# A change to a kernel

A Trainium2 kernel in raw Bass. Each change is traced through the code before it is run; then its result is given, and at the end why.

## The inputs

From the reference program:

~~~python
D_MODEL = 1024
BATCH = 1
SEQ = 256
DEPTH = 2
HEAD_DIM = 64
SWA_Q_HEADS = 8
SWA_KV_HEADS = 2
SWA_WINDOW = 128
SB_HEADS = 8
SB_Q_BLOCK = 128
MOBA_HEADS = 8
MOBA_BLOCK = 256
MOBA_TOPK = 3
MOBA_Q_CHUNK = 16
BRANCH_WIDTH = 512
N_BRANCHES = 3
D_FF = 2816
CONV_WIDTH = 3
ROPE_THETA = 10000.0
RMS_EPS = 1e-6
IN_SIZES = (
    SWA_Q_HEADS * HEAD_DIM, SWA_KV_HEADS * HEAD_DIM, SWA_KV_HEADS * HEAD_DIM,
    SB_HEADS * HEAD_DIM, SB_HEADS * HEAD_DIM, SB_HEADS * HEAD_DIM,
    MOBA_HEADS * HEAD_DIM, MOBA_HEADS * HEAD_DIM, MOBA_HEADS * HEAD_DIM,
    N_BRANCHES * D_MODEL,
)
D_IN = sum(IN_SIZES)
CHUNK = 64
Q_BLOCK = 128
ROPE_BASE = 10000.0
LN_EPS = 1e-5
NEG = -1e30
RET_HEADS = 4
RET_DIM = 64
RET_W = RET_HEADS * RET_DIM
MLA_HEADS = 8
MLA_NOPE = 64
MLA_ROPE = 32
MLA_V = 64
MLA_Q_RANK = 256
MLA_KV_RANK = 128
MLA_W = MLA_HEADS * MLA_V
MLSTM_HEADS = 4
MLSTM_DIM = 64
MLSTM_W = MLSTM_HEADS * MLSTM_DIM
MLSTM_CONV = 4
MIX_W = RET_W + MLA_W + MLSTM_W
TOP_K = 2
def setup_inputs(seed=0):
    out = dict(first_inputs(seed))
    for name, value in second_inputs(seed + 1).items():
        if name != "x":
            out[name + "_2"] = value
    return out
def setup_inputs(seed=0):
    import zlib
    import numpy as np
    out = dict(_drawn_inputs(seed))
    spreads = {}
    factors = {'norm_mix': 2.988,
     'sinks': 4.243,
     'conv_b': 4.336,
     'ret_gn_w_2': 27.938,
     'mla_q_norm_w_2': 8.0,
     'mla_kv_norm_w_2': 8.0,
     'mlstm_conv_b_2': 7.128,
     'mlstm_b_i_2': 24.879,
     'mlstm_gn_w_2': 32.802,
     'ln1_w_2': 3.454,
     'ln1_b_2': 3.196,
     'ln2_w_2': 3.613,
     'ln2_b_2': 3.276}
    for name, (base, spread) in spreads.items():
        noise = np.random.default_rng([zlib.crc32(name.encode()), seed]).standard_normal(out[name].shape)
        drawn = base * np.exp(spread * noise) if base else spread * noise
        out[name] = jnp.asarray(drawn.astype(out[name].dtype))
    for name, factor in factors.items():
        out[name] = (out[name] * factor).astype(out[name].dtype)
    return out
~~~

## The kernel

This version passes the check below. Parts that the changes do not touch are left out, as marked.

~~~python
import itertools
from contextlib import ExitStack, contextmanager
import numpy as np
import concourse.bass as bass
from concourse import mybir
F32 = mybir.dt.float32
F32R = mybir.dt.float32r
I32 = mybir.dt.int32
ALU = mybir.AluOpType
ACT = mybir.ActivationFunctionType
AX = mybir.AxisListType
P = 128
S = 256
TT = S // P
# ... lines 15 to 17 left out
DH = 64
# ... lines 19 to 22 left out
RAW = 6
# ... lines 24 to 26 left out
FF_SUBS = D_FF // 256
EXP_STEPS = D_EXP // 512
A_LAYER = 15 + 18 + 6 + 3 * FF_SUBS
# ... lines 30 to 33 left out
class Waits:
# ... lines 35 to 43 left out
    def next(self, sem, n=1):
        return self._count(sem.name, n, FREE_AT_START.get(sem.name, 0))
# ... lines 46 to 54 left out
    def repeat(self, count, per, end=lambda: None):
        before, turns, chunk, rings = dict(self.passed), dict(self.turns), self.chunk, self.rings
        with self.engine.Fori(0, count) as i:
# ... lines 58 to 60 left out
            if per.get("chunks"):
                self.rings = i * (per["chunks"] // RAW) + rings
# ... lines 63 to 68 left out
        for name, n in per.items():
            if name == "chunks":
                if type(count) is int:
                    self.chunk = chunk + count * n
                else:
                    self.rings = count * (n // RAW) + rings
            elif type(count) is int:
# ... lines 76 to 78 left out
    def take(self):
        c, self.chunk = self.chunk, self.chunk + 1
        return c % RAW, self.rings + c // RAW, self.rings * RAW + c
# ... lines 82 to 87 left out
SHARED_TABLES = [("ident", P), ("rot64", P), ("cos64", S), ("sin64", S)]
A_TABLES, A_COLS = table_columns(SHARED_TABLES + [
    ("band", S), ("causal", S), ("before01", 3 * P), ("before", 3 * P), ("tri", P), ("ones", P)])
B_TABLES, B_COLS = table_columns(SHARED_TABLES + [
# ... lines 92 to 101 left out
QA, KA, QB, KB, QC, KC, A_TILES = 0, 4, 5, 9, 13, 17, 21
class Memory:
    def __init__(self, nc, ctx):
        def sb(name, shape, dt=F32):
            return ctx.enter_context(nc.sbuf_tensor(name, shape, dt))
        def sem(name):
            return ctx.enter_context(nc.semaphore(name))
        with nc.sbuf_tensor("raw", [P, RAW, CH], F32) as raw:
            self.raw = raw
        self.w_lo = sb("w_lo", [P, RAW, CH], F32R)
        self.w_hi = sb("w_hi", [P, RAW, CH], F32R)
# ... lines 113 to 117 left out
        self.nat = sb("nat", [P, TT, D])
        self.arena = sb("arena", [P, 7680])
# ... lines 120 to 123 left out
        self.small = sb("small", [P, 256])
        self.units = sb("units", [P, COUNT + 1], I32)
        self.places = sb("places", [P, 2 * TT], I32)
        self.token_rows = nc.dram_tensor("token_rows", (UNITS * P, D), F32, kind="Internal").ap()
        self.unit_rows = nc.dram_tensor("unit_rows", (UNITS * P, D), F32, kind="Internal").ap()
        self.zeros = sb("zeros", [P, P], F32R)
        self.bank = [ctx.enter_context(nc.psum_tensor(f"bank{i}", [P, 512], F32))[:] for i in range(8)]
        self.raw_full = [sem(f"raw_full{i}") for i in range(RAW)]
        self.hi_ready = sem("hi_ready")
        self.lo_ready = sem("lo_ready")
        self.w_used = sem("w_used")
        self.to_act = [sem(f"to_act{i}") for i in range(8)]
        self.to_dve = [sem(f"to_dve{i}") for i in range(8)]
        self.free = [sem(f"bank_free{i}") for i in range(8)]
# ... lines 138 to 150 left out
        self.nat_ready = sem("nat_ready")
        self.act_hi = sem("act_hi")
        self.hT_ready = sem("hT_ready")
        self.x_ready = sem("x_ready")
# ... lines 155 to 160 stand in the diff
        self.exped = sem("exped")
        self.probs_ready = sem("probs_ready")
        self.probs_turned = sem("probs_turned")
        self.pt_ready = sem("pt_ready")
# ... lines 165 to 212 left out
    def tab(self, tables, name, a=0, b=None):
        lo, hi = tables[name]
        return self.tables[:, lo + a:hi if b is None else lo + b]
class Engine:
    def __init__(self, nc, mem, engine, isa, before=None):
        self.nc, self.m, self.eng, self.isa = nc, mem, engine, isa
        self.w = before.w if before else Waits(engine)
class Tensor(Engine):
    def __init__(self, nc, mem, engine, isa, before=None):
# ... lines 222 to 224 left out
    def bank(self, b):
        if b in self.known:
            self.known.remove(b)
        else:
            self.eng.wait_ge(self.m.free[b], self.w.reuse(self.m.free[b]))
        return self.m.bank[b]
    def chunk(self):
        slot, _, number = self.w.take()
# ... lines 233 to 244 left out
    def turned(self, outs, w, width, x, kt, n=S, col=0, m=P, ks=None):
        hi, lo = (a[:, 0:kt * width].rearrange("p (k c) -> p k c", k=kt) for a in w)
        for g, out in enumerate(outs):
            for k in range(*(ks or (0, kt))):
                c = slice(col + g * m, col + (g + 1) * m)
                xs = tuple(a[:, 0:n] for a in self.tile(x, k))
                last = self.three(out, (hi[:, k, c], lo[:, k, c]), xs, k == 0 and (g == 0 or ks is None), k == kt - 1)
# ... lines 252 to 261 left out
    def zero(self, b):
        bank, zeros = self.bank(b), self.m.zeros[:]
# ... lines 264 to 266 left out
    def used(self, last):
        last.then_inc(self.m.w_used, 1)
    def stay_warm(self, n=WARM):
        bank, zeros = self.bank(0), self.m.zeros[:]
        for _ in range(n):
            self.isa.matmul(bank, zeros, zeros.unsqueeze(1).to_broadcast([P, 4, P]), start=True, stop=True)
        self.known.add(0)
    def opening(self):
        bank, zeros = self.bank(0), self.m.zeros[:]
        for _ in range(WARM):
            last = self.isa.matmul(bank, zeros, zeros.unsqueeze(1).to_broadcast([P, 4, P]), start=True, stop=True)
        last.then_inc(self.m.free[0], 1)
    def turn_x(self, ident):
        m = self.m
        for half in range(2):
# ... lines 282 to 296 left out
        bank = self.bank(b)
# ... lines 298 to 301 left out
    def turn_rows(self, src, banks, ident, tiles=KT):
# ... lines 303 to 309 left out
    def rotate(self, src, b, rot, n):
        m = self.m
        self.eng.wait_ge(m.kq_copied, self.w.next(m.kq_copied))
        bank = self.bank(b)
        last = self.isa.matmul(bank[:, 0:n * S], rot, src, start=True, stop=True)
        last.then_inc(m.to_dve[b], 1)
    def scores(self, b, parts):
        bank = self.bank(b)
# ... lines 318 to 325 left out
        bank = self.bank(b)
# ... lines 327 to 388 left out
class Scalar(Engine):
    def settle(self):
        self.eng.drain()
    def split(self, n=1):
        m = self.m
        for _ in range(n):
            slot, loads, _ = self.w.take()
# ... lines 396 to 399 left out
        for half in halves:
# ... lines 401 to 407 left out
    def high_turned(self, banks, hi, scales=None, tiles=range(KT)):
        m = self.m
        for j, b in enumerate(banks):
            self.eng.wait_ge(m.to_act[b], self.w.next(m.to_act[b]))
            for k in range(2 * j, min(2 * j + 2, len(tiles))):
                at = (k % 2) * S
                last = self.isa.activation(hi[:, tiles[k], :], m.bank[b][:, at:at + S], ACT.Copy,
                                           scale=1.0 if scales is None else scales[:, k:k + 1])
            last.then_inc(m.act_hi, 1)
    def copy_out(self, b, pairs, to=None):
        m = self.m
        for dst, src, *scale in pairs:
            last = self.isa.activation(dst, src, ACT.Copy, scale=scale[0] if scale else 1.0)
        last.then_inc(m.free[b] if to is None else to, 1)
        if to is not None:
            self.eng.drain().then_inc(m.free[b], 1)
# ... lines 424 to 457 left out
class Vector(Engine):
    def settle(self):
        self.eng.drain()
    def split(self, n=1):
        m = self.m
        for _ in range(n):
            slot, _, number = self.w.take()
            self.eng.wait_ge(m.hi_ready, number + 1)
            self.isa.tensor_tensor(m.w_lo[:, slot, :], m.raw[:, slot, :], m.w_hi[:, slot, :].bitcast(F32),
                                   ALU.subtract).then_inc(m.lo_ready, 1)
    def low_half(self, half, banks, hi, lo, scales=None):
        self.low_turned(banks, hi, lo, scales, range(4 * half, 4 * half + 4))
    def low_turned(self, banks, hi, lo, scales=None, tiles=range(KT)):
        m = self.m
        for j, b in enumerate(banks):
            self.eng.wait_ge(m.act_hi, self.w.next(m.act_hi))
            for k in range(2 * j, min(2 * j + 2, len(tiles))):
                at = (k % 2) * S
                src = m.bank[b][:, at:at + S]
                h = hi[:, tiles[k], :].bitcast(F32)
                if scales is None:
                    last = self.isa.tensor_tensor(lo[:, tiles[k], :], src, h, ALU.subtract)
                else:
                    last = self.isa.scalar_tensor_tensor(lo[:, tiles[k], :], src, scales[:, k:k + 1], h,
                                                         ALU.mult, ALU.subtract)
            last.then_inc(m.free[b], 1)
# ... lines 484 to 492 left out
    def roped(self, b, tile, n, cos, sin, scratch=None):
        m = self.m
        self.settle()
        self.eng.wait_ge(m.to_dve[b], self.w.next(m.to_dve[b]))
        dst = m.arena[:, tile * S:(tile + n) * S].rearrange("p (n s) -> p n s", n=n)
        rot = m.bank[b][:, 0:n * S].rearrange("p (n s) -> p n s", n=n)
        tmp = m.probs[:, 0:2, 0:S] if scratch is None else scratch.rearrange("p (n s) -> p n s", s=S)
        tmp = tmp[:, 0:n, :]
        c = cos.unsqueeze(1).to_broadcast([P, n, S])
        s = sin.unsqueeze(1).to_broadcast([P, n, S])
        self.isa.tensor_tensor(dst, dst, c, ALU.mult)
# ... lines 504 to 509 stand in the diff
        self.settle()
        self.eng.wait_ge(m.to_dve[b], self.w.next(m.to_dve[b]))
        self.eng.wait_ge(m.probs_turned, self.w.reuse(m.probs_turned))
        self.isa.memset(m.small[:, 10:11], 0.0)
        for t, a, e, mk in ((0, 0, P, mask[:, P:S]), (1, P, 384, mask)):
            i = 2 * hh + t
            last = self.isa.tensor_tensor_reduce(m.probs[:, hh, a:e], m.bank[b][:, a:e], mk, self.scale, first(h),
                                                 ALU.add, ALU.max, m.small[:, 16 + i:17 + i])
        last.then_inc(m.free[b], 1)
    def subtrahends(self, pair, mask, scale, sink=None, banks=4):
        m = self.m
        self.scale = scale
        first = 4 * (pair % 2)
        for hh in (2 * pair, 2 * pair + 1):
            self.maxima(hh, mask, lambda h: NEG if sink is None else sink[:, h:h + 1], banks)
        self.settle()
        maxi = m.small[:, 16 + first:20 + first]
        if sink is not None:
            by_token = [a.rearrange("p (h t) -> p h t", t=TT) for a in (m.small[:, 48 + first:52 + first], maxi)]
            for t in range(TT):
                self.isa.tensor_tensor(by_token[0][:, :, t], sink[:, 2 * pair:2 * pair + 2], by_token[1][:, :, t],
                                       ALU.subtract)
        self.isa.tensor_scalar(m.small[:, 24 + first:28 + first], maxi, -1.0, None, ALU.mult)
        self.eng.drain().then_inc(m.negm, 1)
    def divided(self, pair, sink=None):
# ... lines 535 to 538 left out
        if sink is not None:
# ... lines 540 to 549 left out
    def softmax_heads(self, tile0, mask, scale, sink=None):
        def subtrahends(pair):
            self.subtrahends(pair, mask, scale, sink)
# ... lines 553 to 565 left out
    def oT_low(self, pair, tile0, out=(6, 7)):
# ... lines 567 to 569 left out
        self.isa.tensor_tensor(m.oT_lo[:, tile0 + pair, :], m.bank[b][:, 0:S],
                               m.oT_hi[:, tile0 + pair, :].bitcast(F32), ALU.subtract).then_inc(m.free[b], 1)
# ... lines 572 to 578 left out
        for which in range(2):
# ... lines 580 to 604 left out
        for h in range(8):
            a = m.probs[:, h % 4, :]
            self.eng.wait_ge(m.n_ready, self.w.next(m.n_ready))
            self.isa.tensor_tensor(a, a, before, ALU.mult).then_inc(m.lom_ready, 1)
# ... lines 609 to 617 stand in the diff
A_V = A_TILES * S
A_VW = P + 512 + 512
NORM_MIX, NORM_FFN, CONV, SINKS, A_PARAMS = 0, 8, 16, 16 + 16 * FF_SUBS, 24 + 16 * FF_SUBS
def a_tile(m, i, n=1):
    return m.arena[:, i * S:(i + n) * S]
def a_v(m, t, a, b):
    return m.arena[:, A_V + t * A_VW + a:A_V + t * A_VW + b]
# ... lines 625 to 631 stand in the diff
            self.turn_half(m.x, 0, (0, 1), ident)
        self.two_by_halves([self.bank(b) for _, _, b in STICK_IN[0:2]], m.x, (2, 3), ident)
        self.spread_roots(0, ident)
# ... lines 635 to 641 stand in the diff
                        a_tile(m, KA)[(h % 2) * DH:(h % 2 + 1) * DH, :])],
            lambda h: [a_v(m, t, (h % 2) * DH, (h % 2 + 1) * DH) for t in range(TT)], ident,
            itertools.chain(self.unit(2), self.unit(3)))
        self.eng.wait_ge(m.roped, w.next(m.roped, 4))
        self.eng.wait_ge(m.copied, w.next(m.copied, 2))
        self.softmax_beside(
            lambda h: [(a_tile(m, QC + h // 2)[(h % 2) * DH:(h % 2 + 1) * DH, :],
                        a_tile(m, KC + h // 2)[(h % 2) * DH:(h % 2 + 1) * DH, :])],
            lambda h: [a_v(m, t, P + 512 + h * DH, P + 512 + (h + 1) * DH) for t in range(TT)], ident,
            itertools.chain(self.unit(0), self.unit(1)))
        for part, _ in enumerate(self.unit(4, 0)):
            if part == 3:
                self.eng.wait_ge(m.oT_ready, w.next(m.oT_ready))
        for part, _ in enumerate(self.unit(5, 4)):
            if part == 1:
                self.eng.wait_ge(m.nat_ready, w.next(m.nat_ready))
                self.turn_half(m.nat, 0, (0, 1), ident)
# ... lines 659 to 661 left out
    def two_by_halves(self, banks, src, turn_banks, ident, roots=None):
# ... lines 663 to 665 left out
        for i, bank in enumerate(banks):
            chunks.append(self.chunk())
            self.turned([bank[:, 0:S], bank[:, S:2 * S]], chunks[i], S, hT, KT, ks=(0, 4))
            if i == 0:
                self.eng.wait_ge(m.x_half, self.w.next(m.x_half))
                self.turn_half(src, 1, turn_banks, ident)
        self.coming = {4, 6}
        for i, (bank, c) in enumerate(zip(banks, chunks)):
            if i and roots is not None:
                self.spread_roots(roots, ident)
            self.used(self.turned([bank[:, 0:S], bank[:, S:2 * S]], c, S, hT, KT, ks=(4, KT)))
    def project_halves(self, ident):
        m = self.m
        merged = (m.oT_hi, m.oT_lo)
        for half in range(2):
            banks = [self.bank(4 + 2 * half), self.bank(5 + 2 * half)]
            for k0, kt in ((0, 4), (4, 2), (6, 2)):
                c = self.chunk()
                if half == 0 and k0 == 0:
# ... lines 685 to 687 left out
                    self.turn_half(m.nat, 1, (2, 3), ident)
# ... lines 689 to 705 left out
        last = self.rows([m.bank[4], m.bank[5]], c, D, hid, 2, 0, total, opened=j > 0)
# ... lines 707 to 724 left out
    def inputs(self, job):
        m, hT = self.m, (self.m.hT_hi, self.m.hT_lo)
        kind, _, b = job
        if kind == "rows":
# ... lines 729 to 732 left out
        bank, c = self.bank(b), self.chunk()
        if kind == "turned":
            last = self.turned([bank[:, 0:S], bank[:, S:2 * S]], c, S, hT, KT)
        else:
            self.turned([bank[:, 0:S]], c, S, hT, KT)
# ... lines 738 to 744 stand in the diff
            bank = self.bank(h % 4)
            self.isa.matmul(bank[:, 0:S], k[:, 0:P], q, start=True, stop=False, skip_group_check=True)
            self.isa.matmul(bank[:, S:S + P], k[:, P:S], q[:, P:S], start=False, stop=False,
                            skip_group_check=True).then_inc(m.to_act[h % 4], 1)
        def sums(h):
            bank, lom = m.bank[h % 4], m.probs[:, h % 4, :]
            tri, ones = m.tab(A_TABLES, "tri"), m.tab(A_TABLES, "ones")
            self.eng.wait_ge(m.lom_ready, self.w.next(m.lom_ready))
            self.isa.matmul(bank[:, 0:S], tri, lom[:, 0:S], start=False, stop=False, skip_group_check=True)
            self.isa.matmul(bank[:, P:S], ones, lom[:, S:S + P], start=False, stop=False, skip_group_check=True)
            self.isa.matmul(bank[:, S:S + P], tri, lom[:, S:S + P], start=False, stop=True,
# ... lines 756 to 792 stand in the diff
        m = self.m
        gates = [self.bank(base), self.bank(base + 1)]
        for half in range(2):
            c = self.chunk()
# ... lines 797 to 821 left out
    def up(self, p):
        m = self.m
        for b in (2 * p, 2 * p + 1):
            bank = self.bank(b)
            self.used(self.turned([bank[:, 0:S], bank[:, S:2 * S]], self.chunk(), S, (m.hT_hi, m.hT_lo), KT))
# ... lines 827 to 832 left out
        last = self.rows([m.bank[4], m.bank[5]], c, D, hid, 2, 0, total, opened=True)
# ... lines 834 to 850 left out
class ScalarA(Scalar):
    def layer(self, layer):
# ... lines 853 to 860 left out
        self.inputs_out(STICK_IN[4])
        self.stick_beside_inputs(4)
# ... lines 863 to 882 left out
    def turned_half(self, half, banks, hi, scales=None):
        self.high_turned(banks, hi, scales, range(4 * half, 4 * half + 4))
    def gates(self, n=1):
        m = self.m
        for _ in range(n):
# ... lines 888 to 891 left out
    def inputs_out(self, job):
        m = self.m
        kind, tile, b = job
        self.eng.wait_ge(m.w_used, self.w.product_done())
# ... lines 896 to 907 stand in the diff
            if h >= 4:
                self.settle()
            self.eng.wait_ge(m.to_act[h % 4], self.w.next(m.to_act[h % 4]))
            self.isa.activation(m.probs[:, h % 4, :], m.bank[h % 4][:, 0:384], ACT.Abs)
        def exps():
            self.settle()
            for hh in range(4):
                self.isa.activation(m.probs[:, hh, :], m.probs[:, hh, :], ACT.Exp, scale=-1.0)
# ... lines 916 to 922 left out
            self.isa.activation(m.probsT[:, h % 2, :], m.probs[:, h % 4, :], ACT.Exp).then_inc(m.pt_ready, 1)
        self.settle()
        self.eng.wait_ge(m.probs_free, self.w.next(m.probs_free))
        for h in range(4):
# ... lines 927 to 958 stand in the diff
        self.inputs_out(VC)
        weights(6)
        weights(7)
# ... lines 962 to 996 left out
def gate_rows(m, t):
    return a_tile(m, GATE_ROWS + 2 * t, 2)
# ... lines 999 to 1006 left out
class VectorA(Vector):
    def layer(self, layer):
        m, w = self.m, self.w
        self.layer_now = layer
        sinks = m.cols(layer, SINKS, 8)
        cos, sin = m.tab(A_TABLES, "cos64"), m.tab(A_TABLES, "sin64")
# ... lines 1013 to 1020 left out
        self.roots_out(0, cos, sin)
# ... lines 1022 to 1030 left out
        self.stick_beside_inputs(4, m.roots(1), m.roots(2))
        self.softmax_beside(0, m.tab(A_TABLES, "band"), sinks, (2, 3), None)
        self.softmax_beside(8, m.tab(A_TABLES, "causal"), None, (0, 1), 3)
# ... lines 1034 to 1067 left out
    def roots_out(self, b, cos=None, sin=None):
# ... lines 1069 to 1072 left out
        last = self.isa.tensor_copy(m.roots(0), row)
        if cos is not None:
            self.isa.tensor_tensor(m.roots(1), cos, row, ALU.mult)
            last = self.isa.tensor_tensor(m.roots(2), sin, row, ALU.mult)
        last.then_inc(m.free[b], 1)
        self.settle()
    def scaled_out(self, job, behind=0):
        m = self.m
        _, tile, b = job
        self.eng.wait_ge(m.w_used, self.w.product_done(behind))
        dst = a_tile(m, tile, 2).rearrange("p (n s) -> p n s", n=2)
        src = m.bank[b][:].rearrange("p (n s) -> p n s", n=2)
        roots = m.roots(0).unsqueeze(1).to_broadcast([P, 2, S])
        if tile in (QB, QB + 2):
            last = self.isa.scalar_tensor_tensor(dst, src, SCALE, roots, ALU.mult, ALU.mult)
        else:
            last = self.isa.tensor_tensor(dst, src, roots, ALU.mult)
        last.then_inc(m.free[b], 1)
        self.eng.drain().then_inc(m.qk_ready, 1)
    def stick_beside_inputs(self, tile0, cos, sin):
# ... lines 1093 to 1100 stand in the diff
                self.eng.wait_ge(m.l_ready, self.w.next(m.l_ready))
                self.isa.scalar_tensor_tensor(a, m.bank[hh][:, 0:384], 0.0, a, ALU.max, ALU.add) \
                    .then_inc(m.n_ready, 1)
        def log_weights():
            for hh in range(4):
                self.eng.wait_ge(m.to_dve[hh], self.w.next(m.to_dve[hh]))
                self.isa.tensor_tensor(m.probs[:, hh, :], m.bank[hh][:, 0:384], neg, ALU.add) \
                    .then_inc(m.logw_ready, 1)
                self.eng.drain().then_inc(m.free[hh], 1)
        self.settle()
        self.eng.wait_ge(m.probs_turned, self.w.all_free(m.probs_turned))
        self.isa.memset(m.small[:, 11:12], 0.0).then_inc(m.probs_free, 1)
        self.split(2)
        magnitudes()
        rope(QA0)
        self.split(1)
        log_weights()
        rope(QA1)
        self.split(1)
        rope(KVA)
        self.split(1)
        self.oT_low(0, tile0, (4, 4))
        rope(QC0)
        self.split(1)
        self.oT_low(1, tile0, (4, 4))
        rope(QC1)
        self.split(1)
        magnitudes()
        rope(KC0)
        self.split(1)
        log_weights()
        self.split(1)
        rope(KC1)
        self.oT_low(2, tile0, (4, 3))
        self.oT_low(3, tile0, (4, 3))
    def softmax_beside(self, tile0, mask, sink, units, before):
        self.subtrahends(0, mask, SCALE, sink, 2)
        if before is not None:
# ... lines 1139 to 1159 left out
    def gate_in(self, u, base=4, rows=0):
        m = self.m
        at = BIASES[u // 2] * S + 512 * (u % 2)
        bias = m.arena[:, at:at + 512]
# ... lines 1164 to 1166 left out
        self.eng.wait_ge(m.w_used, self.w.product_done())
        for t in range(TT):
            self.isa.scalar_tensor_tensor(gate_rows(m, t), m.bank[base + t][:], m.small[:, 4 + t:5 + t], bias,
                                          ALU.mult, ALU.add).then_inc(m.gate_in, 1)
            self.eng.drain().then_inc(m.free[base + t], 1)
    def weigh_rows(self, u, base=4):
        m = self.m
        half = u % 2
        self.eng.wait_ge(m.w_used, self.w.product_done())
        for t in range(TT):
            self.eng.wait_ge(m.gate_out, self.w.next(m.gate_out))
            out = m.nat[:, t, 512 * half:512 * half + 512]
            dst = out if u // 2 == 1 else gate_rows(m, t)
            self.isa.tensor_tensor(dst, gate_rows(m, t), m.bank[base + 2 + t][:], ALU.mult) \
                .then_inc(m.free[base + 2 + t], 1)
            if u // 2 != 1:
                self.settle()
                self.isa.tensor_tensor(out, out, dst, ALU.add)
    def add_half(self, half, products=None):
        m = self.m
        if products is None:
            self.eng.wait_ge(m.to_dve[4], self.w.next(m.to_dve[4]))
        else:
            self.eng.wait_ge(m.w_used, products)
        for t in range(TT):
            b = 4 + 2 * half + t
            x = m.x[:, t, 512 * half:512 * half + 512]
            self.isa.tensor_tensor(x, x, m.bank[b][:], ALU.add).then_inc(m.free[b], 1)
        self.eng.drain().then_inc(m.x_half, 1)
        self.eng.drain().then_inc(m.x_ready, 1)
    def conv(self, bank, dst, at):
# ... lines 1198 to 1200 left out
        for g in range(2):
            src = bank[:, g * S:(g + 1) * S]
# ... lines 1203 to 1210 left out
    def hidden(self, p, j, ahead=0):
# ... lines 1212 to 1215 left out
        for b, dst, half in ((2 * p, gate, 0), (2 * p + 1, value, 1)):
# ... lines 1217 to 1220 left out
            self.eng.wait_ge(m.w_used, self.w.product_done())
            scaled = hidden_scaled(m)
            self.isa.tensor_tensor(by_parts(scaled), by_parts(m.bank[b][:]),
                                   m.roots(0).unsqueeze(1).to_broadcast([P, 2, S]), ALU.mult).then_inc(m.free[b], 1)
# ... lines 1225 to 1233 left out
        self.isa.tensor_tensor(m.oT_lo[:, 2 * s:2 * s + 2, :], value, m.oT_hi[:, 2 * s:2 * s + 2, :].bitcast(F32),
                               ALU.subtract).then_inc(m.hid_ready, 1)
# ... lines 1236 to 1274 left out
class TensorB(TensorA):
    def mixer(self):
        m, w = self.m, self.w
        ident = m.tab(B_TABLES, "ident")
        rot64, rot32 = m.tab(B_TABLES, "rot64"), m.tab(B_TABLES, "rot32")
# ... lines 1280 to 1285 left out
        for half in range(2):
            self.used(self.rows(banks, self.chunk(), 384, hT, 4, 4 * half, KT, n=384))
        bank = self.bank(4)
# ... lines 1289 to 1318 left out
        bank = self.bank(b)
# ... lines 1320 to 1324 left out
    def latent_heads(self, ident):
# ... lines 1326 to 1358 left out
        self.eng.wait_ge(m.roped, w.next(m.roped, 4))
# ... lines 1360 to 1435 left out
    def out_rows(self, v_of, n, to):
# ... lines 1437 to 1446 left out
        first.then_inc(to[0], 1)
        last.then_inc(to[1], 1)
# ... lines 1449 to 1453 left out
        bank = self.bank(2)
# ... lines 1455 to 1505 left out
        bank = self.bank(b)
        for half in range(2):
# ... lines 1508 to 1511 left out
        bank = self.bank(2)
# ... lines 1513 to 1548 left out
class ScalarB(ScalarA):
    def mixer(self, layer):
# ... lines 1551 to 1556 left out
        self.eng.wait_ge(m.w_used, self.w.product_done())
        for t in range(TT):
# ... lines 1559 to 1564 left out
            self.eng.drain().then_inc(m.free[6 + t], 1)
        self.eng.drain().then_inc(m.squares, 1)
        self.split(1)
        self.eng.wait_ge(m.w_used, self.w.product_done())
        for i in range(4):
            last = self.isa.activation(b_tile(m, KR)[32 * i:32 * i + 32, :], m.bank[4][0:32, 0:S], ACT.Copy)
        last.then_inc(m.kq_copied, 1)
        self.eng.drain().then_inc(m.keys_out, 1)
        self.split(1)
        self.eng.wait_ge(m.w_used, self.w.product_done())
# ... lines 1575 to 1578 left out
        self.eng.wait_ge(m.w_used, self.w.product_done())
# ... lines 1580 to 1584 left out
        self.isa.activation(l, l, ACT.Exp, scale=-1.0)
        self.settle()
        self.isa.activation(l, l, ACT.Ln, bias=1.0).then_inc(m.l_ready, 1)
        self.split(1)
        self.eng.wait_ge(m.w_used, self.w.product_done())
        for b, tile, to in ((5, QR, m.kq_copied), (6, QN, m.copied), (7, QN + 2, m.copied)):
            self.copy_out(b, [(b_tile(m, tile, 2), m.bank[b])], to)
        self.split(1)
        self.eng.wait_ge(m.w_used, self.w.product_done())
# ... lines 1594 to 1617 left out
        self.eng.wait_ge(m.w_used, self.w.product_done())
        for t in range(TT):
            self.isa.activation(r_v(m, t), m.bank[4 + t][:, 0:S], ACT.Copy)
            self.isa.activation(v_aug(m, t)[:, :, 0:DH], by_head(m.bank[4 + t][:, S:2 * S]), ACT.Copy) \
                .then_inc(m.free[4 + t], 1)
# ... lines 1623 to 1643 left out
        self.eng.wait_ge(m.w_used, self.w.product_done())
        for t in range(TT):
            self.isa.activation(m.nat[:, t, 512:768], m.bank[4 + t][:, 0:S], ACT.Silu)
        for t in range(TT):
            self.isa.activation(m.nat[:, t, 768:D], m.bank[4 + t][:, S:2 * S], ACT.Sigmoid).then_inc(m.free[4 + t], 1)
# ... lines 1649 to 1652 left out
    def conv_rows_out(self, b, i):
        m = self.m
        self.eng.wait_ge(m.w_used, self.w.product_done())
        self.isa.activation(conv_rows(m, i), m.bank[b], ACT.Copy).then_inc(m.free[b], 1)
        self.eng.drain().then_inc(m.conv_raw, 1)
    def decays(self, h):
        m = self.m
        bank, e = M_BANKS[h], decays(m, h)
# ... lines 1661 to 1664 left out
        last.then_inc(m.free[bank], 1)
# ... lines 1666 to 1674 left out
    def hidden(self, p, ahead=0):
# ... lines 1676 to 1678 left out
        self.eng.wait_ge(m.w_used, self.w.product_done())
        self.isa.activation(hidden_gate(m), m.bank[2 * p], ACT.Silu).then_inc(m.silu_done, 1)
        self.eng.drain().then_inc(m.free[2 * p], 1)
# ... lines 1682 to 1684 left out
    def experts(self):
# ... lines 1686 to 1696 left out
        with w.repeat(units, ACT_UNIT):
# ... lines 1698 to 1713 left out
            self.eng.wait_ge(m.w_used, self.w.product_done(1))
            self.eng.wait_ge(m.y_free, self.w.reuse(m.y_free))
            for half in range(2):
                self.isa.copy(y_rows(m)[:, 512 * half:512 * half + 512], m.bank[4 + half]) \
                    .then_inc(m.free[4 + half], 1)
            self.eng.drain().then_inc(m.y_rows, 1)
    def gate_rows(self):
        m = self.m
        self.eng.wait_ge(m.h_rows, self.w.reuse(m.h_rows))
        self.eng.wait_ge(m.w_used, self.w.product_done())
        self.isa.activation(g_rows(m), m.bank[0], ACT.Silu).then_inc(m.silu_done, 1)
        self.eng.drain().then_inc(m.free[0], 1)
# ... lines 1726 to 1736 left out
class VectorB(VectorA):
# ... lines 1738 to 1752 left out
    def mixer(self, layer):
# ... lines 1754 to 1758 left out
        cos64, sin64 = m.tab(B_TABLES, "cos64"), m.tab(B_TABLES, "sin64")
# ... lines 1760 to 1777 left out
        last.then_inc(m.free[4], 1)
# ... lines 1779 to 1789 left out
        blocks, scale = m.tab(B_TABLES, "blocks"), (DH + 32) ** -0.5
# ... lines 1791 to 1808 left out
        self.isa.tensor_copy(m.small[:, AT:AT + 16], m.bank[4][:, 0:16]).then_inc(m.free[4], 1)
        self.eng.drain().then_inc(m.cols_turned, 1)
        self.convolved(1, MK, par)
        for h in range(4):
# ... lines 1813 to 1817 left out
            self.isa.tensor_tensor(m.probs[:, h, S:384], m.bank[h][:, S:384], decay[:, 0:P], ALU.mult) \
                .then_inc(m.free[h], 1)
# ... lines 1820 to 1840 left out
        for t in range(TT):
            self.isa.tensor_tensor(cell_rows[t], out[t][:, :, 0:DH], d[t].unsqueeze(2).to_broadcast([P, 4, DH]), ALU.mult) \
                .then_inc(m.free[6 + t], 1)
# ... lines 1844 to 1856 left out
        self.eng.wait_ge(m.w_used, self.w.product_done())
# ... lines 1858 to 1883 left out
    def state_pairs(self, heads):
        m, w = self.m, self.w
        for h in heads:
# ... lines 1887 to 1891 left out
            self.eng.drain().then_inc(m.free[h], 1)
# ... lines 1893 to 1924 left out
    def scaled_half(self, half, banks, tokens=range(TT)):
        m = self.m
        c = slice(512 * half, 512 * half + 512)
        for t in tokens:
            b = banks[t]
            self.isa.scalar_tensor_tensor(m.x[:, t, c], m.x[:, t, c], ALPHA, m.bank[b], ALU.mult, ALU.add) \
                .then_inc(m.free[b], 1)
# ... lines 1932 to 1935 left out
    def normed_by_tokens(self, at, loaded, banks):
# ... lines 1937 to 1944 left out
        for t in range(TT):
            if t == 0:
                self.eng.wait_ge(m.to_dve[banks[0]], w.next(m.to_dve[banks[0]]))
            else:
                self.eng.wait_ge(m.w_used, w.product_done())
# ... lines 1950 to 2002 left out
    def hidden(self, p, ahead=0):
# ... lines 2004 to 2007 left out
        self.eng.wait_ge(m.w_used, self.w.product_done())
# ... lines 2009 to 2012 left out
        self.isa.tensor_tensor(m.oT_lo[:, 2 * p:2 * p + 2, :], hidden_value(m), m.oT_hi[:, 2 * p:2 * p + 2, :].bitcast(F32),
                               ALU.subtract).then_inc(m.hid_ready, 1)
        self.eng.drain().then_inc(m.free[2 * p + 1], 1)
    def route(self):
# ... lines 2017 to 2020 left out
        self.eng.wait_ge(m.w_used, self.w.product_done())
        tt, ts = self.isa.tensor_tensor, self.isa.tensor_scalar
        sel, lg, gate, place = (route_part(m, i) for i in (0, 1, 2, 3))
        best, second, tmp = (route_part(m, i) for i in (4, 5, 6))
# ... lines 2025 to 2027 left out
        after, better, greater = (a.rearrange("p (t e j) -> p t e j", t=TT, e=8) for a in eights)
        for t in range(TT):
            self.isa.tensor_copy(lg[:, 8 * t:8 * t + 8], m.bank[t][:, 0:8]).then_inc(m.free[t], 1)
        slots = m.tab(B_TABLES, "slots")
        def by_tile(a):
            return a.rearrange("p (t e) -> p t e", t=TT)
# ... lines 2034 to 2059 left out
        tt(d, vals[:, 2:4], vals[:, 0:2], ALU.subtract).then_inc(m.d_ready, 1)
        self.eng.wait_ge(m.placed, w.next(m.placed))
        self.isa.scalar_tensor_tensor(place, m.bank[2][:, 0:16], 1.0, sel, ALU.add, ALU.mult)
        self.isa.tensor_copy(counts, m.bank[2][:, 16:24]).then_inc(m.free[2], 1)
# ... lines 2064 to 2091 left out
    def rows_of_tokens(self):
# ... lines 2093 to 2100 left out
        def by_tile(a):
            return a.rearrange("p (t e) -> p t e", t=TT)
# ... lines 2103 to 2126 left out
    def gathered(self):
        m = self.m
        for j, b in enumerate((6, 7)):
            self.eng.wait_ge(m.act_hi, self.w.next(m.act_hi))
            self.isa.tensor_tensor(m.hT_lo[:, 4 * j:4 * j + 4, 0:P], by_head(m.bank[b]),
                                   m.hT_hi[:, 4 * j:4 * j + 4, 0:P].bitcast(F32), ALU.subtract).then_inc(m.free[b], 1)
        self.eng.drain().then_inc(m.x_here, 1)
    def hidden_rows(self):
# ... lines 2135 to 2137 left out
        self.eng.wait_ge(m.w_used, self.w.product_done())
        self.isa.tensor_tensor(h_rows(m), g_rows(m), m.bank[1], ALU.mult).then_inc(m.h_rows, 1)
        self.eng.drain().then_inc(m.free[1], 1)
    def hidden_turned(self, at=0):
        m = self.m
        self.eng.wait_ge(m.hid_hi, self.w.next(m.hid_hi))
        self.isa.tensor_tensor(m.oT_lo[:, at:at + 4, 0:P], by_head(m.bank[2]), m.oT_hi[:, at:at + 4, 0:P].bitcast(F32),
                               ALU.subtract).then_inc(m.hid_ready, 1)
        self.eng.drain().then_inc(m.free[2], 1)
# ... lines 2147 to 2178 left out
        for half in range(2):
# ... lines 2180 to 2195 left out
def program(nc, inp, out):
    with ExitStack() as ctx:
# ... lines 2198 to 2200 left out
        def _(sp):
# ... lines 2202 to 2204 left out
            def load(chunk):
                raw, _, number = w.take()
                sp.wait_ge(m.w_used, number + 1)
                sp.dma_start(m.raw[:, raw, :], inp["weights"][chunk]).then_inc(m.raw_full[raw], 16)
            blanks = [(m.token_rows, u) for u in range(1, UNITS)] + [(m.unit_rows, u) for u in range(N_EXP, UNITS)]
            def blank(rows, unit):
                sp.dma_start(rows[unit * P:(unit + 1) * P].rearrange("p (n c) -> p n c", n=4),
                             m.all_cols[:, BLANK].unsqueeze(1).to_broadcast([P, 4, D // 4])).then_inc(m.blanked, 16)
# ... lines 2213 to 2229 left out
            with w.repeat(units, {"chunks": UNIT}) as u:
                for at, first, end in ((0, RAW, UNIT), (1, 0, RAW)):
# ... lines 2232 to 2239 left out
        def _(pool):
            e = Pool(nc, m, pool, nc.gpsimd)
            nc.gpsimd.memset(m.small[:, HALF:HALF + 8], -0.5)
            nc.gpsimd.memset(m.zeros[:].bitcast(F32), 0.0)
            pool.drain().then_inc(m.start, 1)
            for sem in [m.hi_ready, m.lo_ready, m.w_used, m.probs_turned, m.weighed, m.h_rows, m.x_turned, m.y_free] + m.free:
# ... lines 2246 to 2249 left out
            for layer in range(DEPTH):
                e.power((2, 4), 4)
                e.stick_heads(m.tab(A_TABLES, "before01"))
                for i in (1, 0, 2):
                    pool.wait_ge(m.weighed, e.w.next(m.weighed, 8))
                    pool.dma_start(a_tile(m, BIASES[i], 4), inp["b_gate"][layer, i * D:(i + 1) * D].partition_broadcast(P)) \
                        .then_inc(m.rows_loaded, 16)
                pool.dma_start(a_tile(m, NORM_FINAL_ROW, 4), inp["norm_final"].partition_broadcast(P)) \
# ... lines 2258 to 2264 left out
            for layer in range(DEPTH):
# ... lines 2266 to 2268 left out
                for at, loaded in ((LN1, m.rows_loaded), (LN2, m.rows2_loaded)):
                    pool.dma_start(m.arena[:, at:at + 2 * D], inp["norms"][layer, at:at + 2 * D].partition_broadcast(P)) \
# ... lines 2271 to 2280 left out
        def _(act):
# ... lines 2282 to 2293 left out
        def _(dve):
# ... lines 2295 to 2310 left out
        def _(pe):
# ... lines 2312 to 2317 left out
            for layer in range(DEPTH):
                b.mixer()
                b.turn_x(m.tab(B_TABLES, "ident"))
                if layer == 0:
                    b.feed_forward()
            b.route()
            b.experts()
def turning_tables(half):
# ... lines 2326 to 2331 stand in the diff
        if i % (2 * half) < half:
            r[i + half, i] = -1.0
        else:
            r[i - half, i] = 1.0
    return r
def tables_a():
    i = np.arange(P)
    causal = np.where(i[None, :] <= i[:, None], 0.0, NEG)
    window = np.where(i[None, :] > i[:, None], 0.0, NEG)
    before = i[:, None] < i[None, :]
# ... lines 2342 to 2348 stand in the diff
        tri=np.where(i[:, None] >= i[None, :], -1.0, 0.0), ones=-one)
    return np.concatenate([parts[n] for n in A_TABLES], 1).astype(np.float32)
def chunk_of(w, kt=None):
    k, n = w.shape
# ... lines 2353 to 2355 left out
def layer_chunks_a(w_in, w_branch, w_out, w_up, w_down):
    o = np.cumsum([0, 512, 128, 128, 512, 512, 512, 512, 512, 512])
    qa, ka, va, qb, kb, vb, qc, kc, vc = (w_in[:, o[i]:o[i + 1]] for i in range(9))
    heads = qa.reshape(D, 8, DH)
    paired = np.stack([heads[:, 0:4], heads[:, 4:8]], 2).reshape(D, 512)
    out = []
    def turned(w):
# ... lines 2363 to 2365 left out
    turned(qb), turned(kb), rows(vb)
    turned(paired)
    turned(np.concatenate([ka, va], 1))
    heads_in_pairs = [np.concatenate([w_branch[0].reshape(8, DH, D)[[j // 2 + 4 * (j % 2) for j in range(8)]]
                                      .reshape(512, D)]), w_branch[1], w_branch[2]]
    turned(qc), turned(kc), rows(vc)
# ... lines 2372 to 2375 left out
    for half in range(2):
        for a, b in ((0, 512), (512, 768), (768, 1024)):
            out.append(chunk_of(w_out[a:b, 512 * half:512 * half + 512]))
    def up(j):
        turned(w_up[:, j * S:(j + 1) * S])
        turned(w_up[:, D_FF + j * S:D_FF + (j + 1) * S])
# ... lines 2382 to 2386 left out
    assert len(out) == A_LAYER, len(out)
# ... lines 2388 to 2394 left out
def tables_b():
    i = np.arange(P)
    one = np.ones((P, P))
    cos, sin = turning_tables(16)
    before = i[:, None] < i[None, :]
    limit = (i // 64 + 1) * 64
    in_block = np.where(i[None, :] < limit[:, None], 0.0, NEG)
    ago = (i[None, :] - i[:, None]).astype(np.float64)
    decay = []
    for h in range(4):
        log_gamma = np.log1p(-2.0 ** (-5.0 - h))
        decay += [np.where(ago >= 0, np.exp(np.maximum(ago, 0) * log_gamma), 0.0) * SCALE,
                  np.exp((ago + P) * log_gamma) * SCALE]
    parts = dict(
        rot32=rotation(16), cos32=cos, sin32=sin, blocks=np.concatenate([0 * one, in_block], 1),
        decay=np.concatenate(decay, 1), causalT=np.where(i[None, :] < i[:, None], -NEG, 0.0), ones=one,
        below=np.where(before, 1.0, 0.0), slots=np.broadcast_to(i, (P, P)))
    return np.concatenate([parts[n] for n in B_TABLES if n in parts], 1).astype(np.float32)
# ... lines 2413 to 2425 left out
def mixer_chunks_b(w_in, w_uq, w_ukv, w_out):
# ... lines 2427 to 2432 left out
    keys_and_gates = np.zeros((D, KEY_GATES), np.float32)
# ... lines 2434 to 2445 left out
        for half in range(2):
# ... lines 2447 to 2495 left out
~~~

## The check

Each version is built for the chip and then run in the instruction-level simulator with its race detector on. The run must end, and the outputs must be finite and agree with the reference within bounds. A version can fail by a data race, a semaphore race, a deadlock, NaN or inf, wrong values, a read of memory that it has not written, or a refusal by the build. The simulator fills memory that was never written with NaN and refuses most reads of bytes that still belong to an earlier tile.

## Change 1, to the kernel above

~~~diff
--- before.py
+++ after.py
@@ -155,6 +155,7 @@
         self.x_half = sem("x_half")
         self.qk_ready = sem("qk_ready")
         self.kq_copied = sem("kq_copied")
+        self.v_copied = sem("v_copied")
         self.roped = sem("roped")
         self.copied = sem("copied")
         self.negm = sem("negm")
@@ -504,6 +505,20 @@
         self.isa.tensor_tensor(tmp, rot, s, ALU.mult).then_inc(m.free[b], 1)
         self.settle()
         self.isa.tensor_tensor(dst, dst, tmp, ALU.add).then_inc(m.roped, 1)
+    def turned_by_positions(self, b, tile, n, cos, sin, scratch):
+        m = self.m
+        self.settle()
+        def by_tile(a):
+            return a.rearrange("p (n s) -> p n s", n=n)
+        dst, src = by_tile(m.arena[:, tile * S:(tile + n) * S]), by_tile(m.bank[b][:, 0:n * S])
+        tmp = by_tile(scratch[:, 0:n * S])
+        c, s = (a.unsqueeze(1).to_broadcast([P, n, S]) for a in (cos, sin))
+        self.isa.tensor_tensor(dst, src, c, ALU.mult)
+        for a, to in ((0, 32), (32, 0), (64, 96), (96, 64)):
+            last = self.isa.tensor_tensor(tmp[to:to + 32], src[a:a + 32], s[a:a + 32], ALU.mult)
+        last.then_inc(m.free[b], 1)
+        self.settle()
+        self.isa.tensor_tensor(dst, dst, tmp, ALU.subtract).then_inc(m.roped, 1)
     def maxima(self, h, mask, first, banks=4):
         m = self.m
         b, hh = h % banks, h % 4
@@ -609,9 +624,9 @@
 STICK_IN = [
     ("turned", QB, 5), ("turned", QB + 2, 6), ("turned", KB, 7), ("turned", KB + 2, 5), ("rows", P, (6, 7))]
 QA0, QA1, KVA, QC0, QC1, KC0, KC1 = SOFTMAX_IN = [
-    ("turned", QA, 5), ("turned", QA + 2, 6), ("k and v", KA, 5),
-    ("turned", QC, 7), ("turned", QC + 2, 6), ("turned", KC, 5), ("turned", KC + 2, 7)]
-ROTATED_IN = dict(zip((QA, QA + 2, KA, QC, QC + 2, KC, KC + 2), (7, 6, 5, 7, 6, 5, 5)))
+    ("turned", QA, 5), ("turned", QA + 2, 6), ("k and v", KA, 7),
+    ("turned", QC, 5), ("turned", QC + 2, 6), ("turned", KC, 7), ("turned", KC + 2, 5)]
+STICK_CHUNKS = 6
 VC = ("rows", P + 512, (6, 7))
 BIASES = {1: 5, 0: 0, 2: 13}
 GATE_ROWS, NORM_FINAL_ROW = 9, 17
@@ -625,7 +640,7 @@
 class TensorA(Tensor):
     def layer(self, layer):
         m, w = self.m, self.w
-        ident, rot = m.tab(A_TABLES, "ident"), m.tab(A_TABLES, "rot64")
+        ident = m.tab(A_TABLES, "ident")
         if layer == 0:
             self.eng.wait_ge(m.shared_loaded, 16)
             self.eng.wait_ge(m.x_half, w.next(m.x_half))
@@ -635,7 +650,7 @@
         for job in STICK_IN[2:]:
             self.inputs(job)
         self.eng.wait_ge(m.qk_ready, w.next(m.qk_ready, 4))
-        self.stick_beside_inputs(rot)
+        self.stick_beside_inputs()
         self.eng.wait_ge(m.roped, w.next(m.roped, 3))
         self.softmax_beside(
             lambda h: [(a_tile(m, QA + h // 2)[(h % 2) * DH:(h % 2 + 1) * DH, :],
@@ -738,7 +753,7 @@
             for t in range(TT):
                 last = self.rows([bank[:, S + t * P:S + (t + 1) * P]], c, S, hT, KT, 0, KT, col=P, n=P, t0=t)
         self.used(last)
-    def stick_beside_inputs(self, rot):
+    def stick_beside_inputs(self):
         m = self.m
         def logits(h):
             q, k = (a_tile(m, x + h // 2)[(h % 2) * DH:(h % 2 + 1) * DH, :] for x in (QB, KB))
@@ -756,37 +771,27 @@
                             skip_group_check=True).then_inc(m.to_dve[h % 4], 1)
         def out(h, b=4):
             self.weigh_pair(h, lambda h: [a_v(m, t, P + h * DH, P + (h + 1) * DH) for t in range(TT)], b)
-        def rotation(job):
-            _, tile, _ = job
-            self.rotate(a_tile(m, tile, 1 if tile == KA else 2), ROTATED_IN[tile], rot, 1 if tile == KA else 2)
         for h in range(4):
             logits(h)
         self.inputs(QA0)
         self.inputs(QA1)
-        rotation(QA0)
         self.inputs(KVA)
-        rotation(QA1)
         for h in range(4):
             sums(h)
         self.inputs(QC0)
-        rotation(KVA)
         self.eng.wait_ge(m.copied, self.w.next(m.copied, 2))
         out(0)
         logits(4)
         logits(5)
         self.inputs(QC1)
-        rotation(QC0)
         out(2)
         logits(6)
         logits(7)
         self.inputs(KC0)
-        rotation(QC1)
         self.inputs(KC1)
-        rotation(KC0)
         for h in range(4, 8):
             sums(h)
         self.inputs(VC)
-        rotation(KC1)
         out(4)
         out(6, 3)
     def unit(self, u, base=4):
@@ -896,12 +901,11 @@
         if kind == "rows":
             for t in range(TT):
                 self.copy_out(b[t], [(a_v(m, t, tile, tile + 512), m.bank[b[t]][:], m.small[:, 4 + t:5 + t])], m.copied)
-        elif kind == "turned":
-            self.copy_out(b, [(a_tile(m, tile, 2), m.bank[b][:], 1.0)], m.kq_copied)
         else:
-            self.copy_out(b, [(a_tile(m, tile), m.bank[b][:, 0:S], 1.0)]
-                          + [(a_v(m, t, 0, P), m.bank[b][:, S + t * P:S + (t + 1) * P], m.small[:, 4 + t:5 + t])
-                             for t in range(TT)], m.kq_copied)
+            for t in range(TT):
+                last = self.isa.activation(a_v(m, t, 0, P), m.bank[b][:, S + t * P:S + (t + 1) * P], ACT.Copy,
+                                           scale=m.small[:, 4 + t:5 + t])
+            last.then_inc(m.v_copied, 1)
     def stick_beside_inputs(self, tile0):
         m = self.m
         def magnitude(h):
@@ -927,32 +931,26 @@
             magnitude(h)
         self.split(1)
         exps()
-        self.inputs_out(QA0)
         self.split(1)
         logs()
-        self.inputs_out(QA1)
         self.split(1)
         self.inputs_out(KVA)
         self.split(1)
         weights(0)
         weights(1)
-        self.inputs_out(QC0)
         self.split(1)
         magnitude(4)
         magnitude(5)
         self.oT_high(1, tile0, (4, 4))
         weights(2)
         weights(3)
-        self.inputs_out(QC1)
         self.split(1)
         magnitude(6)
         magnitude(7)
         self.oT_high(3, tile0, (4, 4))
         exps()
-        self.inputs_out(KC0)
         self.split(1)
         logs()
-        self.inputs_out(KC1)
         self.split(2)
         weights(4)
         weights(5)
@@ -1093,8 +1091,12 @@
         m = self.m
         neg = m.tab(A_TABLES, "before")
         def rope(job):
-            _, tile, _ = job
-            self.roped(ROTATED_IN[tile], tile, 1 if tile == KA else 2, cos, sin, m.nat[:, 0, 0:512])
+            _, tile, b = job
+            if job is KVA:
+                self.eng.wait_ge(m.v_copied, self.w.next(m.v_copied))
+            else:
+                self.eng.wait_ge(m.w_used, RAW + self.layer_now * A_LAYER + STICK_CHUNKS + 1 + SOFTMAX_IN.index(job))
+            self.turned_by_positions(b, tile, 1 if job is KVA else 2, cos, sin, m.nat[:, 0, 0:512])
         def magnitudes():
             for hh in range(4):
                 a = m.probs[:, hh, :]
@@ -2326,6 +2328,13 @@
     inv = np.float32(10000.0) ** (-np.arange(half, dtype=np.float32) / np.float32(half))
     ang = np.arange(S, dtype=np.float32)[None, :] * np.tile(inv, P // half)[:, None]
     return np.cos(ang), np.sin(ang)
+def exchange(half):
+    r = np.zeros((P, P), np.float32)
+    for i in range(P):
+        r[i + half if i % (2 * half) < half else i - half, i] = 1.0
+    return r
+def signed(sin, half):
+    return np.where(np.arange(P)[:, None] % (2 * half) < half, -sin, sin)
 def rotation(half):
     r = np.zeros((P, P), np.float32)
     for i in range(P):
@@ -2342,7 +2351,7 @@
     one = np.ones((P, P))
     cos, sin = turning_tables(DH // 2)
     parts = dict(
-        ident=np.eye(P), rot64=rotation(DH // 2), cos64=cos, sin64=sin,
+        ident=np.eye(P), rot64=exchange(DH // 2), cos64=cos, sin64=signed(sin, DH // 2),
         band=np.concatenate([window, causal], 1), causal=np.concatenate([0 * one, causal], 1),
         before01=np.concatenate([before, one, before], 1),
         before=np.concatenate([np.where(before, 0.0, NEG), 0 * one, np.where(before, 0.0, NEG)], 1),
~~~

### Trace

1. The diff in order.
   - `Memory`: one new semaphore, `v_copied`.
   - `Vector.turned_by_positions`: reads `m.bank[b]`, writes the arena tile and `scratch` (`m.nat[:, 0, 0:512]`), increments `free[b]` and `roped`.
   - `SOFTMAX_IN`: banks become 5, 6, 7, 5, 6, 7, 5. `ROTATED_IN` goes and `STICK_CHUNKS = 6` comes.
   - `TensorA`: `rot` and the seven `rotation(...)` calls go.
   - `ScalarA.inputs_out`: the "turned" branch goes. KVA keeps only the V copies, with `v_copied`. Six calls go.
   - `VectorA.rope`: waits on `v_copied` or on an absolute `w_used` value.
   - Tables: `rot64` becomes an unsigned exchange, `sin64` becomes signed.

2. Arithmetic. For rows 0 to 31, `signed` gives -sin; for rows 32 to 63, +sin. The loop writes tmp[32:64] = src[0:32]·(-sin) and tmp[0:32] = src[32:64]·(+sin). The final `ALU.subtract` gives dst[0:32] = x0·cos - x32·sin and dst[32:64] = x32·cos + x0·sin. The old form had `r[i + half, i] = -1.0`, so out[i] = -x[i+32], then plus sin: the same result. Pairs (64, 96) and (96, 64) serve the second head. The angle repeats every 32 rows through `np.tile(inv, P // half)`, so reading `s` at row a instead of row `to` is right. `roots_out` multiplies cos and sin by the row roots, so the norm scale is still included. All four quadrants of tmp are written before the subtract.

3. Is the table change safe for the second mixer, which shares `rot64` and `sin64`? There `rotate` multiplies by the exchange matrix: out[i] = x[i+32] for low i and x[i-32] for high i. `roped` adds out·sin with -sin on low rows: x0·cos - x32·sin, and x32·cos + x0·sin on high rows. The sign has moved from one table to the other. `rot32=rotation(16)` keeps its signs with the unsigned `sin32`. The lines that consume `sin64` in `VectorB.mixer` are left out; the printed pairing `rotate`/`roped` closes it.

4. Operand legality. `tensor_tensor(tmp[to:to + 32], src[a:a + 32], s[a:a + 32], ALU.mult)` has one PSUM input and one SBUF input, both starting in quadrant a. The Trainium skill's PSUM page allows VectorE at most one tensor input from PSUM; here it is exactly one. The output starts at 0, 32, 64 or 96 over 32 partitions. The VectorE page's hang rule needs two SBUF inputs in different quadrants; the only two-SBUF op is `dst - tmp`, both from partition 0. Widths: n=2 gives 512 columns, n=1 gives 256; `scratch[:, 0:n * S]` fits 512.

5. Same-engine hazards. `dst` and `tmp` are written, then `self.settle()` drains before the subtract reads both. The next call opens with `settle()`, so its writes to `scratch` follow the previous read. `free[b]` is incremented by the last of five readers of the bank; VectorE is a strict FIFO by the Trainium skill's PSUM page, so the earlier readers are not behind it.

6. The absolute wait: `RAW + self.layer_now * A_LAYER + STICK_CHUNKS + 1 + SOFTMAX_IN.index(job)`. `load` waits `w_used >= number + 1` into slot number % 6, so chunk c reuses the slot of c-6; the count therefore starts at RAW, and product c is done at RAW + c + 1. The chunk order is `turned(qb), turned(kb), rows(vb)`: 2 + 2 + 2 = 6, so QA0 is chunk 6. QA0 waits for 6+6+1 = 13, which is product 6. QC0 (index 3) waits for product 9; KC1 (index 6) for product 12; VC is 13 and 14, matching the 15 in `A_LAYER`. Layer 1 adds A_LAYER = 15+18+6+33 = 72. KVA, index 2, goes by `v_copied`. Only PE adds to `w_used` after the start, in program order, so no other increment meets the wait.

7. Does removing calls in Scalar shift `product_done()`? Its body is left out. `scaled_out(job, behind=0)` passes `behind`, which fits a count of chunks taken. With six products counted at `STICK_IN[4]`, the splits before the old calls give 7 for QA0, 8 for QA1, 9 for KVA, 10 for QC0, 11 for QC1, 12 for KC0, 13 for KC1, 15 for VC, each the needed product. The splits stay in place, so KVA still sees 9 and VC 15.

8. KVA on bank 7. Scalar reads columns S to 2S, Vector columns 0 to S, of one bank. Could they collide? Vector does `wait_ge(m.v_copied, self.w.next(m.v_copied))` before any read, and Scalar's last copy carries the increment. Vector alone then frees bank 7, after both readers. PE reads the V rows in the first softmax after `wait_ge(m.roped, w.next(m.roped, 3))`; the third `roped` follows the `v_copied` wait, so V is written by then.

9. Removed waits. Seven `kq_copied` increments and seven waits in `rotate` go together, as do seven `to_dve` pairs and the rotation banks. `roped` still gets 3 then 4. Each job now acquires its bank once and frees it once: QA0 5, QA1 6, KVA 7, QC0 5, QC1 6, KC0 7, KC1 5, then VC 6 and 7.

10. Deadlock, first trips. Vector `split(2)` gives lows 9 and 10; `magnitudes()` waits on Scalar logs of logits 0-3, issued first by PE. `rope(QA0)` needs product 6: available. Low 11 follows, PE does KVA and `sums` 0-3, and `log_weights()` passes. QC0 needs bank 5, freed by `rope(QA0)`. `rope(QA1)` frees 6; low 12. `rope(KVA)` needs Scalar's `inputs_out(KVA)`, which precedes `weights(0)` and needs only product 8.

11. Deadlock, middle and end. Low 10 is before `oT_low(0)`, so PE can do `out(0)`, logits 4 and 5, and QC1 on bank 6. `rope(QC0)` needs product 9: done; it frees 5; low 14. `oT_low(1)` needs `out(2)` and Scalar's magnitudes 6 and 7, all issued by PE before KC0. `rope(QC1)` frees 6; low 15, whose high half Scalar makes after the second `exps()`. KC0 on 7 and KC1 on 5 run. `rope(KC0)` frees 7; low 16; `log_weights()` needs `sums(4..7)`, after KC1: bank and chunk are present. Low 17, then VC on 6 and 7. `rope(KC1)` needs product 12. No cycle; each wait is weaker than the old rotation, which sat one projection later.

12. Who writes the arena tiles now? Vector writes QA to KC directly where Scalar did. Could layer 1 overwrite something still read from layer 0? PE's reads of Q and K precede layer 1's products, for which Vector waits. Gate rows and biases are read by Vector's `gate_in` and `weigh_rows`; Scalar's gate work is waited for by `gate_out`. The norm-final DMA lands on tiles 17 to 20, which are KC; its waiter is in left-out lines. Vector's `w_used` wait for layer 1 follows the whole residual chain, but an ordering of that DMA cannot be read off.

13. Weighing. No fault stands in the printed lines. The riskiest access is Vector's read of bank 7 for KVA beside Scalar's, closed by `wait_ge(m.v_copied, ...)`; next is the hand-computed `w_used` threshold, closed by the chunk order in `layer_chunks_a`. The residual doubt is the hidden DMA waiter on KC and the hidden uses of `sin64`. The forecast is a pass.

Verdict before the run: it passes the check (chance of passing: 83 in 100).

### Result

The version passed the check. It also gave the right result on a Trainium2 chip.

## Why change 1 passed

A near version failed with a data race:

~~~text
RaceCondition: Single-core race (core 0)
READ(arena) without proper synchronization with prior op WRITE(arena) which is Activation instruction #505, but this READ is only synchronized with Activation instructions through #504.
Prior Instruction I-1874 : ACT Activation wait:S[w_used]>=153 out=[dt.float32@arena_set+1024:[[7680, 32], [1, 256]]] in=[dt.float32@bank4_set:[[512, 32], [1, 256]], 0, 1, 0] func=ActivationFunctionType.Copy 
[cut]
~~~

From that version to this one:

~~~diff
--- before.py
+++ after.py
@@ -156,4 +156,5 @@
         self.qk_ready = sem("qk_ready")
         self.kq_copied = sem("kq_copied")
+        self.v_copied = sem("v_copied")
         self.roped = sem("roped")
         self.copied = sem("copied")
@@ -905,5 +906,5 @@
                 last = self.isa.activation(a_v(m, t, 0, P), m.bank[b][:, S + t * P:S + (t + 1) * P], ACT.Copy,
                                            scale=m.small[:, 4 + t:5 + t])
-            last.then_inc(m.kq_copied, 1)
+            last.then_inc(m.v_copied, 1)
     def stick_beside_inputs(self, tile0):
         m = self.m
@@ -1093,5 +1094,5 @@
             _, tile, b = job
             if job is KVA:
-                self.eng.wait_ge(m.kq_copied, self.w.next(m.kq_copied))
+                self.eng.wait_ge(m.v_copied, self.w.next(m.v_copied))
             else:
                 self.eng.wait_ge(m.w_used, RAW + self.layer_now * A_LAYER + STICK_CHUNKS + 1 + SOFTMAX_IN.index(job))
~~~

The change could most easily have broken in the meaning of `kq_copied`. `rotate`, on the Tensor side, waits `self.w.next(m.kq_copied)`, and each engine keeps its own count in `Waits` (`self.w = before.w if before else Waits(engine)`). After the rotations go, Tensor no longer waits on `kq_copied` in the first two layers. With Tensor's count left as it is, Scalar must therefore not increment it there either. The lines that keep this right are `last.then_inc(m.v_copied, 1)` and Vector's wait on `m.v_copied`.

The near version used `kq_copied` for that hand-over. With DEPTH = 2 the semaphore would already stand at 2 when `mixer` starts, while Tensor's count is still 0, so its first wait there asks for 1 and passes at once.

The message fits. The writer waits `w_used>=153`, which is 6 + 2·72 + 3, so three products into the first `mixer`. It copies from bank 4 into 32 arena partitions, as `b_tile(m, KR)[32 * i:32 * i + 32, :]` does before `last.then_inc(m.kq_copied, 1)`. The message does not name the reader; likely it is Tensor's matmul in `rotate`. The deciding rule, that a per-engine count must match every increment of its semaphore that comes before a later wait of that engine on it, comes from the code.

The trace in hindsight. Step 8 carried the hand-over of bank 7 and V, closed by the `v_copied` wait. Step 9 came nearest the real risk: "Seven `kq_copied` increments and seven waits in `rotate` go together" recounts correctly (six turned jobs and KVA). It did not say why KVA's increment needed a semaphore of its own, with Tensor's later waits in `mixer` at stake. Step 7 rested on the left-out `product_done` and an assumed count of six products; step 3 rested on left-out uses of `sin64`; step 12 left the `NORM_FINAL_ROW` load over the KC tiles open. The pass, with the right result on the chip, settles those three for this version.

To carry over. When a change drops an engine's waits on a counted semaphore on which that engine waits again later, check that every increment of it in that phase goes too, moves to another semaphore, or is added to that engine's own count, because that engine's next `w.next` elsewhere still counts from its own passed waits.
